# A change to a kernel

A Trainium2 kernel in raw Bass. Each change is traced through the code before it is run; then its result is given, and at the end why.

## The inputs

From the reference program:

~~~python
D_MODEL = 1024
BATCH = 1
SEQ = 256
DEPTH = 2
N_A = DEPTH // 2
N_B = DEPTH - N_A
LRU_WIDTH = D_MODEL
LRU_HEADS = 8
LRU_BLOCK = LRU_WIDTH // LRU_HEADS
LRU_CONV = 4
LRU_C = 8.0
N_HEADS = 8
HEAD_DIM = D_MODEL // N_HEADS
Q_BLOCK = 128
D_FF = 3 * D_MODEL
FFN_CONV = 3
DN_ALPHA = (2 * DEPTH) ** 0.25
DN_BETA = (8 * DEPTH) ** -0.25
LN_EPS = 1e-5
GRID_W = 64
CTX_LEN = 256
A_GROUPS = 4
A_GROUP_DIM = 128
A_WIDTH = A_GROUPS * A_GROUP_DIM
B_WIDTH = 512
CONV_WIDTH = 31
CONV_PAD = (CONV_WIDTH - 1) // 2
AB_IN = A_WIDTH + 2 * B_WIDTH
AB_MIX = A_WIDTH + B_WIDTH
C_HEADS = 4
C_KV_HEADS = 2
C_GROUP = C_HEADS // C_KV_HEADS
C_HEAD_DIM = 128
C_WIDTH = C_HEADS * C_HEAD_DIM
C_KV_WIDTH = C_KV_HEADS * C_HEAD_DIM
D_HEADS = 4
D_NOPE = 128
D_ROPE = 64
D_V = 128
Q_LORA = 384
KV_LORA = 256
D_WIDTH = D_HEADS * D_V
CD_IN = C_WIDTH + 2 * C_KV_WIDTH + Q_LORA + KV_LORA + D_ROPE
CD_MIX = C_WIDTH + D_WIDTH
ROPE_THETA = 10000.0
N_GROUPS = 4
EXPERTS_PER_GROUP = 8
TOP_K = 2
def setup_inputs(seed=0):
    out = dict(first_inputs(seed))
    for name, value in second_inputs(seed + 1).items():
        if name != "x":
            out[name + "_2"] = value
    return out
def setup_inputs(seed=0):
    import zlib
    import numpy as np
    out = dict(_drawn_inputs(seed))
    spreads = {}
    factors = {'lru_b_in': 3.617,
     'lru_conv_b': 4.266,
     'lru_b_gates': 8.0,
     'lru_b_out': 6.014,
     'ffn_conv_b': 6.565,
     'ctx_2': 3.014,
     'norm_mix_g_2': 3.889,
     'conv_b_2': 7.22,
     'conv_norm_g_2': 5.1,
     'q_norm_g_2': 8.0,
     'k_norm_g_2': 8.0,
     'cq_norm_g_2': 8.0,
     'ckv_norm_g_2': 8.0,
     'router_grp_b_2': 8.0,
     'router_exp_b_2': 5.64}
    for name, (base, spread) in spreads.items():
        noise = np.random.default_rng([zlib.crc32(name.encode()), seed]).standard_normal(out[name].shape)
        drawn = base * np.exp(spread * noise) if base else spread * noise
        out[name] = __import__('jax').numpy.asarray(drawn.astype(out[name].dtype))
    for name, factor in factors.items():
        out[name] = (out[name] * factor).astype(out[name].dtype)
    return out
~~~

## The kernel

This version passes the check below. Parts that the changes do not touch are left out, as marked.

~~~python
from contextlib import ExitStack
import numpy as np
import concourse.bass as bass
from concourse import mybir
ALU = mybir.AluOpType
ACT = mybir.ActivationFunctionType
AX = mybir.AxisListType
F32 = mybir.dt.float32
BF16 = mybir.dt.bfloat16
I32 = mybir.dt.int32
ds = bass.ds
P = 128
D = 1024
KT = D // P
S = 256
# ... lines 16 to 23 left out
MSLOTS = 6
ALPHA = (2 * 2) ** 0.25
LN_EPS = 1e-5
RMS_EPS = 1e-6
NMOD = 6
NE = 32
NG = 4
EFF = 512
B = 64
NTOK = [2 * S, S]
NBLK = [2 * (((2 * n + NE * B) // B + 1) // 2) for n in NTOK]
# ... lines 35 to 37 left out
VEC = {}
_at = 0
for _name, _cols in [
# ... lines 41 to 44 left out
    ("ckv_g", 2), ("final_g", 8),
]:
    VEC[_name] = _at
    _at += _cols
NVEC = _at
TAB = {}
_at = 0
# ... lines 52 to 58 stand in the diff
NTAB = _at
def tables():
    t = np.zeros((P, NTAB), np.float32)
    p = np.arange(P)
    put = lambda name, a: t.__setitem__((slice(0, a.shape[0]), slice(TAB[name], TAB[name] + a.shape[1])), a)
    put("ident", np.eye(P))
    put("suffix", (p[:, None] >= p[None, :]).astype(np.float64))
# ... lines 66 to 76 left out
    for name, dim in (("c", 128), ("d", 64)):
        nf = dim // 4
        inv = (np.float32(10000.0) ** (-np.arange(nf, dtype=np.float32) / np.float32(nf))).astype(np.float32)
        a = np.concatenate([inv[:, None] * row[None], inv[:, None] * col[None]], 0).astype(np.float64)
        cos, sin = np.repeat(np.cos(a), 2, 0), np.repeat(np.sin(a), 2, 0)
        sin[0::2] *= -1
        put("cos_" + name, cos)
# ... lines 84 to 90 stand in the diff
    def __init__(self, eng, sem):
        self.eng, self.sem, self.n, self.turn, self.per, self.start = eng, sem, 0, None, 0, 0
    def mark(self, ins):
        self.n += 1
        ins.then_inc(self.sem, 1)
        return self.n
    def wait(self, n):
        if self.turn is None:
            self.eng.wait_ge(self.sem, n)
        else:
            self.eng.wait_ge(self.sem, self.turn * self.per + n)
    def __call__(self, ins):
        self.wait(self.mark(ins))
    def loop(self, turn, per):
        self.turn, self.per, self.start = turn, per, self.n
    def end_loop(self, turns=None):
        assert self.n - self.start == self.per, (self.n - self.start, self.per)
        self.turn = None
        if turns is not None:
            self.n = self.start + self.per * turns
def build(nc, a, upto=99):
    ctx = ExitStack()
    with ctx:
        def sb(name, shape, dt=F32):
            return ctx.enter_context(nc.sbuf_tensor(name, shape, dt))
# ... lines 116 to 119 left out
        ring = sb("ring", [P, MSLOTS, KT * CH])
        X = sb("X", [P, KT, N2])
        H = sb("H", [P, KT, N2])
        S1 = sb("S1", [P, KT, N2])
        S2 = sb("S2", [P, KT, N2])
        S3 = sb("S3", [P, KT, N2])
        vec = sb("vec", [P, NVEC])
        tab = sb("tab", [P, NTAB])
        std = sb("std", [P, 2, N2])
        modv = sb("modv", [P, 2, 48, 2])
        gsv = sb("gsv", [P, 4, KT, 2])
        cs = sb("cs", [P, 16])
        sp = sb("sp", [P, 8, 8])
        rw = sb("rw", [P, 2, KT, 36])
        rb = sb("rb", [1, 2, 36])
# ... lines 135 to 143 stand in the diff
            return tab[0:rows, TAB[name] + off:TAB[name] + off + n]
        def vc(name, i=0, n=1):
            return vec[:, VEC[name] + i:VEC[name] + i + n]
        ident, ones = tabv("ident", P), tabv("ones", P)
        def flat(t):
            return t[:, :, :].rearrange("p a n -> p (a n)")
        def part(t, off, *dims):
            n = int(np.prod(dims))
            v = flat(t)[:, off:off + n]
            if len(dims) == 2:
                return v.rearrange("p (a b) -> p a b", a=dims[0])
            if len(dims) == 3:
# ... lines 156 to 164 stand in the diff
        slot_of, nth, prev, _users = [], [], [], {}
        def add(name, sources, slots):
            c0[name] = len(chunks)
            for src, s_ in zip(sources, slots, strict=True):
                c = len(chunks)
# ... lines 170 to 195 left out
            return ring[:, s, 0:k * n].rearrange("p (k n) -> p k n", k=k)
        w_landed = sems("w_landed", SLOTS)
        full, free = sems("bank_full", 4), sems("bank_free", 4)
        u0, n_units = {}, 0
# ... lines 200 to 206 stand in the diff
            n_units += n
        def bank(u, n=2 * S):
            return T[:, u % 4, 0:n]
        def pair(u):
            return T[:, u % 4, :].rearrange("p (a n) -> p a n", a=2)
        def take(pe, u):
            if u >= 4:
                pe.wait_ge(free[u % 4], u // 4)
        def got(eng, u):
            eng.wait_ge(full[u % 4], u // 4 + 1)
        def read(eng, u):
            eng.wait_ge(free[u % 4], u // 4 + 1)
# ... lines 219 to 247 left out
        ln_std, ln_nrm, x_ready = sem("ln_std"), sem("ln_nrm"), sem("x_ready")
# ... lines 249 to 252 left out
        gs_ready = sem("gs_ready")
        n_sq, n_ms, n_std, n_nrm, h_ready = sem("n_sq"), sem("n_ms"), sem("n_std"), sem("n_nrm"), sem("h_ready")
        cv_ready, cv_used = sem("cv_ready"), sem("cv_used")
        yc_ready, yn_ready, yb_ready = sem("yc_ready"), sem("yn_ready"), sem("yb_ready")
# ... lines 257 to 265 stand in the diff
        block = ctx.enter_context(nc.Block())
        N_CONST, N_LATE = 2, 5
        att_order, att_u = pipelined(NH, u0["att"])
        so_order, so_u = pipelined(16, u0["soft"])
        def turns(eng, l):
            n = [eng.value_load(plan[0:1, j, 0:1], min_val=1, max_val=NBLK[j] // 2) for j in range(l + 1)]
            return (0, n[0]) if l == 0 else (n[0], n[0] + n[1])
        def turn_of_layer(i, t0, l):
            return i if l == 0 else nc.s_assert_within(i - t0, 0, NBLK[l] // 2 - 1, skip_runtime_bounds_check_because=
                                                       "the loop runs from t0 over at most that many turns")
        ybr, xp, xbr, gi, gr, av = (part(S1, 0, 8, S), part(S1, 2048, 8, S), part(S2, 0, 8, S),
                                    part(S2, 2048, 8, S), part(S3, 0, 8, S), part(S3, 2048, 8, S))
        m2, uu, hs = part(H, 0, 8, S), part(H, 2048, 8, S), part(S1, 2048, 8, S)
        hy, lo = part(S3, 0, 8, S), part(S2, 2048, 8, S)
        lns, lxc, lsq = part(H, 0, 8, S), part(S3, 2048, 8, S), part(S3, 0, 8, S)
        hab, gT = part(S1, 0, 2, 2, S), part(S1, 1024, 2, S)
        macc = part(S1, 1536, 2, 2, CH)
        kT, vv, qT, oT = part(S1, 0, 8, S), part(S1, 2048, 2, D), part(S2, 0, 8, S), part(S2, 2048, 8, S)
        zs, ze, zl, zw = part(S3, 0, 2, 512), part(S3, 1024, 2, 512), part(S3, 2048, 2, 512), part(S3, 3072, 2, 512)
# ... lines 285 to 292 stand in the diff
        kn, vD = part(S3, 0, 4, 512), part(S3, 2048, 4, 512)
        rtmp = part(H, 0, 4, 512)
        pp, pt, oo = part(H, 0, 2, 512), part(H, 1024, 2, 512), part(H, 2048, 8, S)
        def kt8(t, k, n=S):
            return t[:, k, 0:n]
        TT = [NTOK[l] // P for l in range(2)]
        nsq0 = [0, 4, 6, 10, 14, 18]
        ACT_F = ACT.Identity
        @block.sync
        def _(sp_):
            def released(c, i=0):
                for l in range(2):
                    j = c - c0[f"ffn{l}"]
                    if 0 <= j < 5 * NJ:
                        t = j // 5
                        if j % 5 < 2:
                            sp_.wait_ge(f_full, i * 8 + (24 * l + 4 * t + 4))
                        elif j % 5 < 4:
                            sp_.wait_ge(mod_acc_ready, i * 4 + (2 * NJ * l + 2 * t + j % 5 - 1))
                        else:
                            sp_.wait_ge(g_used, i * 8 + (24 * l + 4 * t + 6))
                        return
                u = last_unit[c]
                sp_.wait_ge(full[u % 4], u // 4 + 1)
            def static(c):
# ... lines 318 to 321 left out
                sp_.dma_start(slot(c, k, n), src).then_inc(w_landed[slot_of[c]], 16)
            def ffn(l):
                base = c0[f"ffn{l}"]
# ... lines 325 to 328 left out
                def load(i, p, j, peeled=False):
# ... lines 330 to 337 left out
                    sp_.dma_start(slot(c, src.shape[1], src.shape[2]), src).then_inc(w_landed[slot_of[c]], 16)
# ... lines 339 to 349 left out
            def moe(l):
# ... lines 351 to 353 left out
                def load(m, w):
                    src = w.rearrange("e (k p) n -> p (e k) n", p=P)
                    sp_.dma_start(mslot(m, src.shape[1], src.shape[2]), src).then_inc(r["landed"][m], 16)
                for j in range(3):
                    load(j, weights[j][l][0:1])
                sp_.wait_ge(r["planned"], l + 1)
                t0, t1 = turns(sp_, l)
                def expert(i, at, s):
                    e = sp_.value_load(plan[0:1, l, ds(at * 2 + (1 + s), 1)], min_val=0, max_val=NE - 1)
                    for j, w in enumerate(weights):
                        if j < 2:
                            sp_.wait_ge(r["m_full"], 2 * i + (s + 1))
# ... lines 366 to 373 stand in the diff
                    for s in range(2):
                        expert(i, at, s)
                if l == 0:
                    sp_.wait_ge(r["y_full"], t1 * 2 + 2)
                    for t in range(TT[0]):
                        sp_.wait_ge(r["cg"][t], 32)
# ... lines 380 to 391 left out
            sp_.wait_ge(s_out, 16)
        @block.tensor
        def _(pe):
            def landed(c):
                pe.wait_ge(w_landed[slot_of[c]], 16 * nth[c])
            def dense(c, n_tiles, rhs, u, width, k_tiles=KT, n=CH, m0=0):
                w = slot(c, k_tiles, n)
                per = 512 // width
                for m in range(n_tiles):
# ... lines 401 to 406 left out
                    if m % per == per - 1 or m == n_tiles - 1:
                        ins.then_inc(full[(u + m // per) % 4], 1)
# ... lines 409 to 421 left out
            def ffn(l):
                base = c0[f"ffn{l}"]
# ... lines 424 to 429 left out
                with pe.Fori(0, NJ // 2) as i:
                  for p in range(2):
                    ca, cb, cd = (base + 5 * p + j for j in (0, 1, 4))
# ... lines 433 to 447 left out
                    pe.wait_ge(w_landed[slot_of[cb]], i * 16 + 16 * nth[cb])
# ... lines 449 to 475 left out
            def route(l):
                tt = TT[l]
                for t in range(tt):
                    for hf in range(2):
# ... lines 480 to 484 left out
                        ins.then_inc(full[u % 4], 1)
# ... lines 486 to 493 left out
                ins.then_inc(full[u % 4], 1)
                pe.wait_ge(r["m_ready"], l + 1)
# ... lines 496 to 502 left out
                ins.then_inc(full[u % 4], 1)
                u += 1
                take(pe, u)
                for t in range(tt):
                    ins = pe.matmul(bank(u)[:, 0:NE], ones, m_[:, t, :], start=(t == 0), stop=(t == tt - 1))
                ins.then_inc(full[u % 4], 1)
            def experts(l):
                pe.wait_ge(r["planned"], l + 1)
                t0, t1 = turns(pe, l)
                if l == 0:
                    pe.sem_inc(r["m_full"], 2)
# ... lines 514 to 524 stand in the diff
                        pe.wait_ge(r["landed"][3 * s], 16 * i + 16)
                        pe.wait_ge(r["landed"][3 * s + 1], 16 * i + 16)
                        pe.wait_ge(r["xT"], i + (l + 2))
                        for k in range(KT):
                            for c in range(2):
                                ins = pe.matmul(T[c * B:(c + 1) * B, s, :].rearrange("p (a n) -> p a n", a=2),
                                                xgT[:, k, s * B:(s + 1) * B],
                                                ring[:, 3 * s:3 * s + 2, k * CH + c * 256:k * CH + (c + 1) * 256],
                                                start=(k == 0), stop=(k == KT - 1))
                        ins.then_inc(r["m_full"], 1)
                        if s == 1:
                            turn_tokens(i + 1)
                        pe.wait_ge(r["hm"], 2 * i + (s + 1))
                        for j in range(2):
                            ins = pe.transpose(T[:, 2, j * P:(j + 1) * P], hm[:, s, j * P:(j + 1) * P], ident)
                        ins.then_inc(r["hT_full"], 1)
                        pe.wait_ge(r["landed"][3 * s + 2], 16 * i + 16)
                        pe.wait_ge(r["m_act"], 2 * i + (s + 1))
                        pe.wait_ge(r["hT"], 2 * i + (s + 1))
# ... lines 544 to 549 left out
                        ins.then_inc(r["y_full"], 1)
            def combine(l):
                tt = TT[l]
                pe.wait_ge(r["cb"], 4 + 2 * l)
                per = 4 // tt
                for k in range(KT):
# ... lines 556 to 562 left out
                    if k % per == per - 1:
                        ins.then_inc(full[u % 4], 1)
# ... lines 565 to 570 left out
            for h in range(8):
# ... lines 572 to 577 left out
                ins.then_inc(full[u % 4], 1)
# ... lines 579 to 587 left out
            if upto >= 2:
# ... lines 589 to 592 left out
                for j in range(2):
                    c = c0["kv"] + 2 + j
                    landed(c)
                    for t in range(2):
# ... lines 597 to 601 left out
                        ins.then_inc(full[u % 4], 1)
# ... lines 603 to 607 left out
                for what, h in att_order:
# ... lines 609 to 626 left out
                    ins.then_inc(full[u % 4], 1)
# ... lines 628 to 636 left out
            if upto >= 4:
# ... lines 638 to 645 left out
                for g in range(4):
                    for st in range(2):
# ... lines 648 to 652 left out
                        ins.then_inc(full[u % 4], 1)
                for g in range(4):
# ... lines 655 to 663 left out
                    ins.then_inc(full[u % 4], 1)
# ... lines 665 to 677 left out
            if upto >= 6:
# ... lines 679 to 685 left out
                for t in range(4):
# ... lines 687 to 691 left out
                    if t % 2 == 1:
                        ins.then_inc(full[(u + 4 + t // 2) % 4], 1)
# ... lines 694 to 696 left out
                landed(c + 3)
                dense(c + 3, 1, lambda k: H[:, k, :], u + 9, N2, n=192)
                take(pe, u + 10)
                for k in range(KT):
                    ins = pe.matmul(bank(u + 10)[0:64, :], slot(c + 3, KT, 192)[:, k, P:192], H[:, k, :],
# ... lines 702 to 727 stand in the diff
                wq = slot(c, 3, 768)
                for h in range(4):
                    if h % 2 == 0:
                        take(pe, u + h // 2)
                    for k in range(3):
                        ins = pe.matmul(pair(u + h // 2)[:, h % 2, :], wq[:, k, h * 192:h * 192 + P], cq[:, k, :],
                                        start=(k == 0), stop=(k == 2))
                    if h % 2 == 1:
                        ins.then_inc(full[(u + h // 2) % 4], 1)
                for h in range(4):
# ... lines 738 to 742 left out
                    if h % 2 == 1:
                        ins.then_inc(full[(u + 2 + h // 2) % 4], 1)
                u, c = u0["ukv"], c0["ukv"]
                landed(c)
                pe.wait_ge(cd_n, 2)
                wk = slot(c, 2, D)
                for h in range(4):
# ... lines 750 to 753 left out
                    ins.then_inc(full[(u + h) % 4], 1)
                for t in range(4):
                    take(pe, u + 4 + t)
                    for k in range(2):
                        ins = pe.matmul(bank(u + 4 + t).rearrange("p (h d) -> p h d", h=4),
                                        ckv[:, k, t * P:(t + 1) * P],
# ... lines 760 to 765 stand in the diff
                    take(pe, u + j)
                    rhs = part(S2, 2560 + 512 * j, 512)[0:64, :] if j < 2 else kr[0:64, 0:S]
                    pe.matmul(bank(u + j, 512 if j < 2 else S)[0:64, :], tabv("swap", 64, rows=64), rhs,
                              start=True, stop=True).then_inc(full[(u + j) % 4], 1)
                pe.wait_ge(cd_rot, 2)
                read(pe, u0["ukv"] + 7)
                for what, n in so_order:
# ... lines 773 to 793 left out
                    ins.then_inc(full[u % 4], 1)
# ... lines 795 to 807 left out
        def _(act):
            own = Chain(act, act_own)
            A = nc.scalar.activation
            def layer_norm(i):
                for j in range(4):
                    if j == 0:
                        act.wait_ge(ln_xc, i + 1)
                    A(lsq[:, 2 * j:2 * j + 2, :], lxc[:, 2 * j:2 * j + 2, :], ACT.Square).then_inc(ln_sq, 1)
                act.wait_ge(ln_var, i + 1)
                A(std[:, 0, 0:S], T[:, 7, 0:S], ACT.Sqrt, scale=1.0 / D, bias=LN_EPS).then_inc(ln_std, 1)
                for k in range(KT):
                    act.wait_ge(ln_nrm, 8 * i + k + 1)
                    A(x1[:, k, :], lns[:, k, :], ACT_F, bias=vc("ln_b", 8 * i + k)).then_inc(x_ready, 1)
            def ffn(l):
                with act.Fori(0, NJ // 2) as i:
                    for t, m in ((t, t % 4) for t in range(8)):
                        for h in range(2):
                            cw = 3 * 48 * l + 2 * 48 + 24 * h + t
                            cb = 48 * l + 24 * h + t
# ... lines 827 to 829 left out
                            A(hab[:, m % 2, h, :], T[:, m % 2, h * S:(h + 1) * S], ACT_F,
                              scale=vec[:, ds(i * 8 + (VEC["ffn_conv_w"] + cw), 1)],
                              bias=vec[:, ds(i * 8 + (VEC["ffn_conv_b"] + cb), 1)]).then_inc(f_id, 1)
                        act.wait_ge(f_conv, i * 8 + (24 * l + t + 3))
                        A(hab[:, m % 2, 0, :], hab[:, m % 2, 0, :], ACT.Gelu_apprx_tanh).then_inc(f_gelu, 1)
            def norm(r, src, k_tiles=KT, n=N2, sq=S1, off=0, wait=None, shift=None):
                for j in range(k_tiles // 2):
                    if wait is not None:
                        wait(2 * j + 1)
                    A(sq[:, off + 2 * j:off + 2 * j + 2, 0:n], src[:, 2 * j:2 * j + 2, 0:n],
                      ACT.Square).then_inc(n_sq, 1)
                act.wait_ge(n_ms, r + 1)
                A(std[:, 0, 0:n], T[:, 7, 0:n], ACT.Sqrt, scale=1.0 / (k_tiles * P), bias=RMS_EPS).then_inc(n_std, 1)
                if shift is not None:
                    l, w, q = shift
                    streams = n // S
                    for k in range(KT):
                        act.wait_ge(n_nrm, 8 * q + k + 1)
                        for v in range(streams):
                            ins = A(H[:, k, v * S:(v + 1) * S], H[:, k, v * S:(v + 1) * S], ACT_F,
                                    bias=modv[:, l, 24 * w + k, v:v + 1])
                        ins.then_inc(h_ready, 1)
            def evac(u, out, n=512, rows=P, in_=None, scale=1.0, func=ACT_F, bias=0.0):
                got(act, u)
                A(out, bank(u, n)[0:rows, :] if in_ is None else in_, func, scale=scale, bias=bias)\
                    .then_inc(free[u % 4], 1)
            def route(l):
                tt = TT[l]
# ... lines 858 to 860 left out
                act.wait_ge(r["ge"], l + 1)
                A(rt[:, 512:512 + 5 * tt], rt[:, 512:512 + 5 * tt], ACT.Exp).then_inc(r["gx"], 1)
            def experts(l):
                nc.scalar.preload_act_table(ACT.Silu)
                act.wait_ge(r["planned"], l + 1)
                t0, t1 = turns(act, l)
                if l == 0:
                    for s in range(2):
                        act.sem_inc(r["y_st"][s], 32)
                    act.sem_inc(r["m_act"], 2)
                with act.Fori(t0, t1) as i:
                    at = turn_of_layer(i, t0, l)
                    for s in range(2):
                        act.wait_ge(r["m_full"], 2 * i + (s + 3))
                        A(sg[:, s, :], T[:, s, 0:256], ACT.Silu).then_inc(r["sg"], 1)
                        act.wait_ge(r["y_st"][s], 32 * i + 32)
                        act.wait_ge(r["y_full"], 2 * i + (s + 3))
                        A(yb[:, s, :], T[:, 4 + s, :], ACT.Copy).then_inc(r["m_act"], 1)
                        act.wait_ge(r["m_act"], 2 * i + (s + 3))
                        for n in range(2):
                            act.dma_start(y_rows[ds(at * (2 * B) + s * B, B), n * 512:(n + 1) * 512],
                                          yb[n * B:(n + 1) * B, s, :]).then_inc(r["y_st"][s], 16)
                for s in range(2):
                    act.wait_ge(r["y_st"][s], t1 * 32 + 32)
                act.sem_inc(r["y_all"], 1)
            act.dma_start(x1, a["xT"].rearrange("(k p) n -> p k n", p=P)).then_inc(s_const, 16)
# ... lines 887 to 890 left out
            A(sp[:, 1, :], sp[:, 0, :], ACT.Exp, scale=-1.0).then_inc(s_sp, 1)
            act.wait_ge(s_const, 16 * N_CONST)
            A(cs[:, :], vc("c", 0, 16), ACT.Sigmoid).then_inc(s_cs, 1)
# ... lines 894 to 910 left out
            for k in range(8):
                A(av[:, k, :], gr[:, k, :], ACT.Exp, scale=sp[:, 6, k:k + 1])
                A(m2[:, k, :], gr[:, k, :], ACT.Exp, scale=sp[:, 7, k:k + 1]).then_inc(a_ready, 1)
            act.wait_ge(m2_ready, 1)
            A(m2[:, :, :], m2[:, :, :], ACT.Sqrt).then_inc(mult_ready, 1)
# ... lines 916 to 925 left out
            if upto >= 2:
# ... lines 927 to 931 left out
                for h in range(NH + 2):
                    if h < NH:
# ... lines 934 to 939 left out
                        A(ze[:, h % 2, :], ze[:, h % 2, :], ACT.Ln, bias=1.0).then_inc(at_ln, 1)
                    if 1 <= h <= NH:
                        act.wait_ge(at_e, h)
                        A(zw[:, (h - 1) % 2, :], zw[:, (h - 1) % 2, :], ACT.Exp).then_inc(at_w0, 1)
# ... lines 944 to 949 left out
            if upto >= 4:
# ... lines 951 to 956 left out
                def conv_products(taps):
                    for t in taps:
                        out = S3[:, 4 + t % 4, :] if t else S3[:, 3, :]
                        if t >= 5:
                            act.wait_ge(cv_used, t - 4)
                        A(out.rearrange("p (a n) -> p a n", a=2), U[:, 3, :, t:t + S], ACT_F, scale=vc("conv_w", 4 * t + 3),
                          bias=vc("conv_b", 3) if t == 0 else 0.0).then_inc(cv_ready, 1)
# ... lines 964 to 975 left out
                norm(1, S3, 4, sq=S1, off=4, wait=lambda k: act.wait_ge(yc_ready, 2))
                for m in range(4):
                    act.wait_ge(yn_ready, m + 1)
                    A(S3[:, m, :], S3[:, m, :], ACT.Silu).then_inc(yb_ready, 1)
                norm(2, X, sq=S2, wait=lambda k: read(act, u0["out_ab"] + k), shift=(0, 1, 1))
# ... lines 981 to 983 left out
            if upto >= 6:
                norm(3, X, sq=S2, wait=lambda k: read(act, u0["comb0"] + k), shift=(1, 0, 2))
                u = u0["in_cd"]
                for j in range(2):
                    evac(u + j, part(S1, 512 * j, 512))
                for j in range(2):
                    evac(u + 2 + j, qk[:, 2 + j, :])
                for j in range(2):
                    evac(u + 4 + j, part(S1, 2048 + 512 * j, 512))
                evac(u + 6, part(S1, 3072, 512))
                evac(u + 7, part(S1, 3584, 256), n=256)
# ... lines 995 to 1010 stand in the diff
                for j in range(2):
                    evac(u + 2 + j, part(S2, 2560 + 512 * j, 512)[0:64, :], rows=64)
                u = u0["ukv"]
                for j in range(4):
                    evac(u + j, kn[:, j, :])
                for j in range(4):
                    evac(u + 4 + j, vD[:, j, :])
                for n in range(16 + 2):
                    if n < 16:
                        h = n // 2
                        scale = float(P) ** -0.5 if h < 4 else 192.0 ** -0.5
# ... lines 1022 to 1025 left out
                        A(pp[:, n % 2, :], bank(so_u["a", n]), ACT.Exp, scale=scale, bias=rt[:, 2 * n:2 * n + 1],
                          accum_out=rt[:, 64 + 2 * n:65 + 2 * n]).then_inc(free[so_u["a", n] % 4], 1)
# ... lines 1028 to 1030 left out
                norm(4, X, n=S, wait=lambda k: read(act, u0["out_cd"] + k // 2), shift=(1, 1, 3))
            if upto >= 7:
                route(1)
                experts(1)
                norm(5, X, n=S, sq=S2, wait=lambda k: read(act, u0["comb1"] + k // 2))
        @block.vector
        def _(dve):
            own = Chain(dve, dve_own)
            V = nc.vector
            STT = V.scalar_tensor_tensor
# ... lines 1041 to 1058 left out
            def ffn(l):
                base = c0[f"ffn{l}"]
                if l == 0:
                    dve.sem_inc(f_conv, 2)
                    dve.sem_inc(g_ready, 2)
                    dve.sem_inc(mod_out, 1)
# ... lines 1065 to 1131 left out
            def route(l):
                tt = TT[l]
                for t in range(tt):
                    u = u0[f"rows{l}"] + 2 * t + 1
                    got(dve, u)
                    V.tensor_copy(hrow[:, t, 512:1024], bank(u)).then_inc(free[u % 4], 1)
# ... lines 1138 to 1140 left out
                ge, gap = v3(512, 4), v3(512 + 4 * tt, 1)
# ... lines 1142 to 1145 left out
                iota = lambda w: tab[:, TAB["iota"]:TAB["iota"] + w].unsqueeze(1).to_broadcast([P, tt, w])
# ... lines 1147 to 1169 left out
                V.tensor_tensor(M, oh1, oh2, ALU.add).then_inc(r["m_ready"], 1)
                V.tensor_tensor(gap, m2_, m1, ALU.subtract).then_inc(r["ge"], 1)
                dve.wait_ge(r["gx"], l + 1)
# ... lines 1173 to 1180 left out
                V.tensor_copy(cnt, bank(u + 1, NE)).then_inc(free[(u + 1) % 4], 1)
# ... lines 1182 to 1191 left out
                V.tensor_tensor(tmp, bank(u, n).rearrange("p (t e) -> p t e", t=tt),
                                st.unsqueeze(1).to_broadcast([P, tt, NE]), ALU.add).then_inc(free[u % 4], 1)
# ... lines 1194 to 1196 left out
                own(V.tensor_reduce(gm, oh1, AX.X, ALU.add))
                own(V.tensor_reduce(gi_, oh2, AX.X, ALU.add))
                own(V.tensor_copy(dst[:, 0:tt, 0:1], gm))
                V.tensor_copy(dst[:, 0:tt, 1:2], gi_).then_inc(r["dest"], 1)
                nb_ = NBLK[l]
# ... lines 1202 to 1208 stand in the diff
                own(V.tensor_scalar(fl[:, 1:nb_ + 1], fl[:, 1:nb_ + 1], float(NE - 1), None, ALU.min))
                own(V.tensor_scalar(cmp_[:, 0, 0:nb_ // 2], io[:, 0:nb_ // 2], 2.0, ends[0:1, NE - 1:NE], ALU.mult,
                                    ALU.is_lt))
                own(V.tensor_reduce(fl[:, 0:1], cmp_[:, 0, 0:nb_ // 2], AX.X, ALU.add))
                V.tensor_copy(plan[0:1, l, 0:nb_ + 1], fl).then_inc(r["planned"], 1)
            def tmp_th(nth):
                return rt[:, 384:384 + NE * nth].rearrange("p (e j) -> p e j", e=NE)
            def experts(l):
                dve.wait_ge(r["planned"], l + 1)
# ... lines 1218 to 1234 stand in the diff
                w1, w2 = v3(740), v3(744)
                g0, g1 = part(S1, 0, 4, D), part(S2, 0, 4, D)
                for t in range(tt):
                    dve.wait_ge(r["cg"][t], 32 * (l + 1))
                    own(V.tensor_scalar(g0[:, t, :], g0[:, t, :], w1[:, t:t + 1], None, ALU.mult))
                    STT(out=g0[:, t, :], in0=g1[:, t, :], scalar=w2[:, t:t + 1], in1=g0[:, t, :],
                        op0=ALU.mult, op1=ALU.add).then_inc(r["cb"], 1)
# ... lines 1242 to 1268 left out
            V.tensor_tensor(cs[:, :], cs[:, :], vc("c", 0, 16), ALU.mult).then_inc(s_cs, 1)
# ... lines 1270 to 1300 left out
            if upto >= 2:
# ... lines 1302 to 1307 left out
                mask = tabv("mask", 512)
                for h in range(NH + 1):
# ... lines 1310 to 1318 left out
                    if h >= 1:
                        b = (h - 1) % 2
                        dve.wait_ge(at_w0, h)
                        V.tensor_tensor(zw[:, b, :], zw[:, b, :], mask, ALU.mult).then_inc(at_w, 1)
# ... lines 1323 to 1337 left out
            if upto >= 4:
# ... lines 1339 to 1345 left out
                dve.sem_inc(gs_ready, 1)
# ... lines 1347 to 1369 left out
                dve.sem_inc(yc_ready, 1)
# ... lines 1371 to 1379 left out
                norm(2, lambda k, v: gsv[:, 1, k, v:v + 1])
            if upto >= 5:
                route(0)
                experts(0)
# ... lines 1384 to 1406 stand in the diff
                    got(dve, u + j)
                    x_ = part(S1, 512 * j, 2, S) if j < 2 else qk[:, 2:4, 0:S]
                    t1 = rtmp[:, j, :].rearrange("p (a n) -> p a n", a=2)
                    cos = tabv("cos_c", S).unsqueeze(1).to_broadcast([P, 2, S])
                    sin = tabv("sin_c", S).unsqueeze(1).to_broadcast([P, 2, S])
                    ins = V.tensor_tensor(t1, pair(u + j), sin, ALU.mult)
# ... lines 1413 to 1420 left out
                for j in range(3):
# ... lines 1422 to 1424 left out
                    t1 = rtmp[0:64, 3, 0:w * S].rearrange("p (a n) -> p a n", a=w)
# ... lines 1426 to 1436 left out
                for n in range(16 + 1):
                    if n < 16:
                        scale = float(P) ** -0.5 if n // 2 < 4 else 192.0 ** -0.5
# ... lines 1440 to 1467 left out
        def _(pool):
            own = Chain(pool, pool_own)
            pool.wait_ge(s_tab, 16)
            for dst_, src in (
                (X[:, :, S:N2], a["ctxT"].rearrange("(k p) n -> p k n", p=P)),
                (rw[:, 0], a["router_w"][0].rearrange("(k p) n -> p k n", p=P)),
                (rw[:, 1], a["router_w"][1].rearrange("(k p) n -> p k n", p=P)),
# ... lines 1475 to 1485 stand in the diff
            y_init = y_rows.rearrange("(q p b) (a n) -> q p (b a) n", q=4, p=P, n=CH // 2)
            for q in range(4):
                pool.dma_start(y_init[q], zv.unsqueeze(1).to_broadcast([P, y_init.shape[2], CH // 2]))\
                    .then_inc(r["zeroed"], 16)
            if upto >= 4:
                for t in range(1, CONV):
                    pool.wait_ge(cv_ready, t + 1)
                    ins = pool.tensor_tensor(S3[:, 3, :], S3[:, 3, :], S3[:, 4 + t % 4, :], ALU.add)
# ... lines 1494 to 1533 stand in the diff
                    for k in range(2):
                        pool.indirect_dma_start(g[k][:, t, :], None, y_rows,
                                                bass.IndirectOffsetOnAxis(ap=dst[:, t, k:k + 1], axis=0))\
                            .then_inc(r["cg"][t], 16)
            if upto >= 5: moe(0)
# ... lines 1539 to 1584 left out
~~~

## The check

Each version is built for the chip and then run in the instruction-level simulator with its race detector on. The run must end, and the outputs must be finite and agree with the reference within bounds. A version can fail by a data race, a semaphore race, a deadlock, NaN or inf, wrong values, a read of memory that it has not written, or a refusal by the build. The simulator fills memory that was never written with NaN and refuses most reads of bytes that still belong to an earlier tile.

## Change 1, to the kernel above

~~~diff
--- before.py
+++ after.py
@@ -52,7 +52,7 @@
 for _name, _cols in [
     ("ident", 128), ("suffix", 128), ("before", 128), ("ones", 128), ("swap", 128), ("dft_d", 256),
     ("cos_l", 512), ("sin_l", 512), ("cos_c", 256), ("sin_c", 256), ("cos_d", 256), ("sin_d", 256),
-    ("mask", 512), ("iota", 64), ("thresh", 8),
+    ("mask", 512), ("iota", 128), ("thresh", 8),
 ]:
     TAB[_name] = _at
     _at += _cols
@@ -84,7 +84,7 @@
         put("sin_" + name, sin)
     k = np.arange(S).reshape(2, P).T
     put("mask", (k[:, :, None] < l[None, None, :]).astype(np.float64).reshape(P, 2 * S))
-    put("iota", np.tile(np.arange(64), (P, 1)).astype(np.float64))
+    put("iota", np.tile(p, (P, 1)).astype(np.float64))
     put("thresh", np.tile(np.arange(8) * B, (P, 1)).astype(np.float64))
     return t
 class Chain:
@@ -135,9 +135,6 @@
         zb = sb("zb", [P, CH], BF16)
         rt = sb("rt", [P, 1024])
         dst = sb("dst", [P, 4, 2], I32)
-        tok = sb("tok", [P, 4], I32)
-        zi = sb("zi", [P, NBLK[0] // 2 + 1], I32)
-        ix = sb("ix", [P, 1], I32)
         plan = sb("plan", [1, 2, 64], I32)
         T = ctx.enter_context(nc.psum_tensor("T", [P, 8, 512], F32))
         def tabv(name, n, off=0, rows=P):
@@ -156,9 +153,7 @@
                 return v.rearrange("p (a b c) -> p a b c", a=dims[0], b=dims[1])
             return v
         x1 = X[:, :, 0:S]
-        h_rows = [nc.dram_tensor(f"h_rows{l}", (NTOK[l], D), F32, kind="Internal").ap() for l in range(2)]
         y_rows = nc.dram_tensor("y_rows", (max(NBLK) * B, D), F32, kind="Internal").ap()
-        row_tok = [nc.dram_tensor(f"row_tok{l}", ((NBLK[l] + 2) * B, 1), I32, kind="Internal").ap() for l in range(2)]
         def cols(w, n0, n):
             return w[:, n0:n0 + n].rearrange("(k p) n -> p k n", p=P)
         chunks, c0 = [], {}
@@ -200,7 +195,7 @@
         for name, n in [("lru_in", 8), ("gates", 8), ("lru_out", 4), ("k", 4), ("v", 4), ("q", 4),
                         ("att", 3 * NH), ("attn_out", 4), ("in_ab", 12), ("dft1", 8), ("dft2", 4), ("out_ab", 8),
                         ("rows0", 8), ("logit0", 1), ("rank0", 2), ("comb0", 8),
-                        ("in_cd", 11), ("ss", 6), ("rope_c", 3), ("uq", 4), ("ukv", 8), ("rope_d", 3),
+                        ("in_cd", 11), ("ss", 6), ("uq", 4), ("ukv", 8), ("rope_c", 3), ("rope_d", 3),
                         ("soft", 48), ("out_cd", 4),
                         ("rows1", 4), ("logit1", 1), ("rank1", 2), ("comb1", 4)]:
             u0[name] = n_units
@@ -257,9 +252,9 @@
         act_own, dve_own, pool_own = sem("act_own"), sem("dve_own"), sem("pool_own")
         s_out = sem("s_out")
         r = {k: sem(k) for k in (
-            "rows_st", "ge", "gx", "m_ready", "dest", "planned", "zeroed", "scat", "m_full", "sg", "hm", "hT_full", "hT", "xT", "tr",
-            "y_full", "m_act", "gathers", "y_all", "cb", "xg", "ixl")}
-        for k, n in (("landed", MSLOTS), ("y_st", 2), ("cg", 4)):
+            "ge", "gx", "m_ready", "dest", "planned", "zeroed", "m_full", "sg", "hm", "hT_full", "hT", "xT", "tr",
+            "y_full", "m_act", "oh", "xT_all", "y_all", "cb")}
+        for k, n in (("landed", MSLOTS), ("y_st", 2), ("cg", 4), ("oh_own", 2)):
             r[k] = sems(k, n)
         cd_sq, cd_qk, cd_n, cd_rot = sem("cd_sq"), sem("cd_qk"), sem("cd_n"), sem("cd_rot")
         so_m, so_n = sem("so_m"), sem("so_n")
@@ -285,8 +280,9 @@
         U = part(S2, 0, 4, 2, S + 2 * PADC)
         fa = part(H, 0, 4, 4, 256)
         hrow = part(S2, 0, 4, D)
-        xg, yb = part(S3, 0, D), part(S3, 1024, 2, 512)
+        yb = part(S3, 1024, 2, 512)
         xgT, sg, hm, hT = part(S1, 0, 8, P), part(S1, 1024, 2, 256), part(S1, 1536, 2, 256), part(S1, 2048, 2, 256)
+        onehot = part(S1, 2560, 4, P)
         qk, vC, cq = part(S1, 0, 4, 512), part(S1, 2048, 4, 256), part(S1, 3072, 3, S)
         ckv, kr, qn, qr = part(S2, 0, 2, 512), part(S2, 1024, 512), part(S2, 1536, 4, S), part(S2, 2560, 4, S)
         cdsq, cdr = part(S3, 0, 4, 512), part(H, 2048, 4, 512)
@@ -366,8 +362,6 @@
                         else:
                             sp_.wait_ge(r["y_full"], 2 * i + (s + 1))
                         load(3 * s + j, w[l][ds(e, 1)])
-                sp_.wait_ge(r["xg"], 16 * t0 + 16 * (1 + l))
-                sp_.wait_ge(r["planned"], l + 1)
                 expert(t0, 0, 1)
                 with sp_.Fori(t0 + 1, t1) as i:
                     at = turn_of_layer(i, t0, l)
@@ -514,11 +508,16 @@
                     pe.sem_inc(r["y_full"], 2)
                 def turn_tokens(i):
                     pe.wait_ge(r["xT"], i + (l + 1))
-                    pe.wait_ge(r["xg"], i * 16 + 16 * (1 + l))
+                    pe.wait_ge(r["oh"], i + (l + 1))
                     for k in range(KT):
-                        ins = pe.transpose(T[:, 6 + k // 4, (k % 4) * P:(k % 4 + 1) * P],
-                                           xg[:, k * P:(k + 1) * P], ident)
+                        for t in range(TT[l]):
+                            ins = pe.matmul(T[:, 6 + k // 4, (k % 4) * P:(k % 4 + 1) * P],
+                                            hrow[:, t, k * P:(k + 1) * P], onehot[:, t, :],
+                                            start=(t == 0), stop=(t == TT[l] - 1))
                     ins.then_inc(r["tr"], 1)
+                for j in range(1, 5):
+                    if 2 * TT[l] >= j:
+                        read(pe, u0[f"rows{l}"] + 2 * TT[l] - j)
                 turn_tokens(t0)
                 with pe.Fori(t0, t1) as i:
                     for s in range(2):
@@ -702,26 +701,20 @@
                                     start=(k == 0), stop=(k == KT - 1))
                 ins.then_inc(full[(u + 10) % 4], 1)
                 u = u0["ss"]
+                take(pe, u)
                 pe.wait_ge(cd_sq, 1)
+                for k in range(3):
+                    ins = pe.matmul(bank(u, S), ones, part(S3, 2048, 3, S)[:, k, :], start=(k == 0), stop=(k == 2))
+                ins.then_inc(full[u % 4], 1)
+                take(pe, u + 1)
+                for k in range(2):
+                    ins = pe.matmul(bank(u + 1), ones, part(S3, 3072, 2, 512)[:, k, :], start=(k == 0), stop=(k == 1))
+                ins.then_inc(full[(u + 1) % 4], 1)
+                pe.wait_ge(cd_sq, 2)
                 for j in range(4):
-                    take(pe, u + j)
-                    pe.matmul(bank(u + j), ones, cdsq[:, j, :], start=True, stop=True).then_inc(full[(u + j) % 4], 1)
-                take(pe, u + 4)
-                pe.wait_ge(cd_sq, 2)
-                for k in range(3):
-                    ins = pe.matmul(bank(u + 4, S), ones, part(S3, 2048, 3, S)[:, k, :], start=(k == 0), stop=(k == 2))
-                ins.then_inc(full[(u + 4) % 4], 1)
-                take(pe, u + 5)
-                for k in range(2):
-                    ins = pe.matmul(bank(u + 5), ones, part(S3, 3072, 2, 512)[:, k, :], start=(k == 0), stop=(k == 1))
-                ins.then_inc(full[(u + 5) % 4], 1)
-                u = u0["rope_c"]
-                pe.wait_ge(cd_qk, 1)
-                for j in range(3):
-                    take(pe, u + j)
-                    rhs = qk[:, j, :] if j < 2 else qk[:, 2:4, 0:S]
-                    out = bank(u + j) if j < 2 else pair(u + j)
-                    pe.matmul(out, tabv("swap", P), rhs, start=True, stop=True).then_inc(full[(u + j) % 4], 1)
+                    take(pe, u + 2 + j)
+                    pe.matmul(bank(u + 2 + j), ones, cdsq[:, j, :], start=True, stop=True)\
+                        .then_inc(full[(u + 2 + j) % 4], 1)
                 u, c = u0["uq"], c0["uq"]
                 landed(c)
                 pe.wait_ge(cd_n, 1)
@@ -760,6 +753,13 @@
                                         wk[:, k, :].rearrange("p (h d) -> p h d", h=4)[:, :, P:256],
                                         start=(k == 0), stop=(k == 1))
                     ins.then_inc(full[(u + 4 + t) % 4], 1)
+                u = u0["rope_c"]
+                pe.wait_ge(cd_qk, 1)
+                for j in range(3):
+                    take(pe, u + j)
+                    rhs = qk[:, j, :] if j < 2 else qk[:, 2:4, 0:S]
+                    out = bank(u + j) if j < 2 else pair(u + j)
+                    pe.matmul(out, tabv("swap", P), rhs, start=True, stop=True).then_inc(full[(u + j) % 4], 1)
                 u = u0["rope_d"]
                 read(pe, u0["uq"] + 3)
                 for j in range(3):
@@ -995,16 +995,15 @@
                 for j in range(2):
                     evac(u + 8 + j, ckv[:, j, :])
                 evac(u + 10, kr[0:64, :], rows=64)
-                read(act, u + 3)
-                A(flat(S3)[:, 0:2048], flat(S1)[:, 0:2048], ACT.Square).then_inc(cd_sq, 1)
                 read(act, u + 10)
                 A(part(S3, 2048, 768), part(S1, 3072, 768), ACT.Square)
                 A(part(S3, 3072, 1024), part(S2, 0, 1024), ACT.Square).then_inc(cd_sq, 1)
+                A(flat(S3)[:, 0:2048], flat(S1)[:, 0:2048], ACT.Square).then_inc(cd_sq, 1)
                 u = u0["ss"]
+                evac(u, std[:, 0, 0:S], n=S, func=ACT.Sqrt, scale=1.0 / 384, bias=RMS_EPS)
+                evac(u + 1, std[:, 1, :], func=ACT.Sqrt, scale=1.0 / 256, bias=RMS_EPS)
                 for j in range(4):
-                    evac(u + j, cdr[:, j, :], func=ACT.Sqrt, scale=1.0 / P, bias=RMS_EPS)
-                evac(u + 4, std[:, 0, 0:S], n=S, func=ACT.Sqrt, scale=1.0 / 384, bias=RMS_EPS)
-                evac(u + 5, std[:, 1, :], func=ACT.Sqrt, scale=1.0 / 256, bias=RMS_EPS)
+                    evac(u + 2 + j, cdr[:, j, :], func=ACT.Sqrt, scale=1.0 / P, bias=RMS_EPS)
                 u = u0["uq"]
                 for j in range(2):
                     evac(u + j, part(S2, 1536 + 512 * j, 512))
@@ -1202,7 +1201,8 @@
                 cmp_ = flat(H)[0:1, 0:nb_ * NE].rearrange("p (b e) -> p b e", b=nb_)
                 io = tab[0:1, TAB["iota"]:TAB["iota"] + nb_]
                 fl = rt[0:1, 880:880 + nb_ + 1]
-                dve.wait_ge(r["rows_st"], 16 * (l + 1))
+                for j in range(1, 3):
+                    read(dve, u0[f"rows{l}"] + 2 * tt - j)
                 own(V.tensor_tensor(cmp_, ends[0:1, :].unsqueeze(1).to_broadcast([1, nb_, NE]),
                                     io.unsqueeze(2).to_broadcast([1, nb_, NE]), ALU.is_le))
                 own(V.tensor_reduce(fl[:, 1:nb_ + 1].unsqueeze(2), cmp_, AX.X, ALU.add))
@@ -1218,17 +1218,32 @@
                 t0, t1 = turns(dve, l)
                 if l == 0:
                     dve.sem_inc(r["xT"], 1)
+                oh_own = Chain(dve, r["oh_own"][l])
+                rel = rt[:, 720:728]
+                def rows(i):
+                    for t in range(TT[l]):
+                        oh = onehot[:, t, :]
+                        oh_own(V.tensor_scalar(oh, tabv("iota", P), rel[:, t:t + 1], None, ALU.is_equal))
+                        ins = STT(out=oh, in0=tabv("iota", P), scalar=rel[:, 4 + t:5 + t], in1=oh, op0=ALU.is_equal,
+                                  op1=ALU.add)
+                    ins.then_inc(r["oh"], 1)
                 def tokens(i):
                     dve.wait_ge(r["tr"], i + (l + 1))
                     V.tensor_copy(part(S1, 0, 2, 512), T[:, 6:8, :]).then_inc(r["xT"], 1)
+                rows(t0)
                 tokens(t0)
                 with dve.Fori(t0, t1) as i:
+                    oh_own.loop(turn_of_layer(i, t0, l), 1 + TT[l])
+                    oh_own(V.tensor_scalar(rel, rel, -float(P), None, ALU.add))
+                    rows(i + 1)
                     for s in range(2):
                         dve.wait_ge(r["sg"], 2 * i + (s + 1))
                         V.tensor_tensor(hm[:, s, :], sg[:, s, :], T[:, s, 256:512], ALU.mult).then_inc(r["hm"], 1)
                         dve.wait_ge(r["hT_full"], 2 * i + (s + 1))
                         V.tensor_copy(hT[:, s, :], T[:, 2, 0:256]).then_inc(r["hT"], 1)
                     tokens(i + 1)
+                dve.wait_ge(r["xT"], t1 + (l + 2))
+                dve.sem_inc(r["xT_all"], 1)
             def combine(l):
                 tt = TT[l]
                 v3 = lambda off: rt[:, off:off + tt]
@@ -1384,23 +1399,23 @@
                 combine(0)
             if upto >= 6:
                 norm(3, lambda k, v: gsv[:, 2, k, v:v + 1])
-                read(dve, u0["ss"] + 3)
+                read(dve, u0["ss"] + 1)
+                own(V.reciprocal(std[:, 0, 0:S], std[:, 0, 0:S]))
+                for k in range(3):
+                    ins = STT(out=cq[:, k, :], in0=cq[:, k, :], scalar=vc("cq_g", k), in1=std[:, 0, 0:S],
+                              op0=ALU.mult, op1=ALU.mult)
+                ins.then_inc(cd_n, 1)
+                own(V.reciprocal(std[:, 1, :], std[:, 1, :]))
+                for k in range(2):
+                    ins = STT(out=ckv[:, k, :], in0=ckv[:, k, :], scalar=vc("ckv_g", k), in1=std[:, 1, :],
+                              op0=ALU.mult, op1=ALU.mult)
+                ins.then_inc(cd_n, 1)
+                read(dve, u0["ss"] + 5)
                 own(V.reciprocal(cdr, cdr))
                 own(STT(out=part(S1, 0, 1024), in0=part(S1, 0, 1024), scalar=vc("q_g"), in1=part(H, 2048, 1024),
                         op0=ALU.mult, op1=ALU.mult))
                 STT(out=part(S1, 1024, 1024), in0=part(S1, 1024, 1024), scalar=vc("k_g"), in1=part(H, 3072, 1024),
                     op0=ALU.mult, op1=ALU.mult).then_inc(cd_qk, 1)
-                read(dve, u0["ss"] + 5)
-                own(V.reciprocal(std[:, 0, 0:S], std[:, 0, 0:S]))
-                own(V.reciprocal(std[:, 1, :], std[:, 1, :]))
-                for k in range(3):
-                    ins = STT(out=cq[:, k, :], in0=cq[:, k, :], scalar=vc("cq_g", k), in1=std[:, 0, 0:S],
-                              op0=ALU.mult, op1=ALU.mult)
-                ins.then_inc(cd_n, 1)
-                for k in range(2):
-                    ins = STT(out=ckv[:, k, :], in0=ckv[:, k, :], scalar=vc("ckv_g", k), in1=std[:, 1, :],
-                              op0=ALU.mult, op1=ALU.mult)
-                ins.then_inc(cd_n, 1)
                 u = u0["rope_c"]
                 dve.wait_ge(cd_qk, 1)
                 for j in range(3):
@@ -1475,11 +1490,6 @@
                 (rb[:, 0], a["router_b"][0:1]), (rb[:, 1], a["router_b"][1:2]),
             ):
                 pool.dma_start(dst_, src).then_inc(s_late, 16)
-            own(pool.memset(zi[:, :], 0))
-            for l in range(2):
-                pool.dma_start(row_tok[l].rearrange("(p b) o -> p (b o)", p=P), zi[:, 0:NBLK[l] // 2 + 1])\
-                    .then_inc(r["zeroed"], 16)
-            own(pool.iota(tok[:, :], pattern=[[P, 4]], base=0, channel_multiplier=1))
             pool.wait_ge(s_zero, 1)
             pool.wait_ge(x_ready, 32)
             zv = zb[:, :].bitcast(F32)
@@ -1494,40 +1504,14 @@
                     if t < CONV - 1:
                         ins.then_inc(cv_used, 1)
                         pool.wait_ge(cv_used, t)
+                        pool.wait_ge(cv_used, t)
                     else:
                         ins.then_inc(yc_ready, 1)
             def moe(l):
                 tt = TT[l]
-                for j in (2, 1):
-                    read(pool, u0[f"rows{l}"] + 2 * tt - j)
-                pool.dma_start(h_rows[l].rearrange("(t p) n -> p t n", p=P), hrow[:, 0:tt, :])\
-                    .then_inc(r["rows_st"], 16)
-                pool.wait_ge(r["zeroed"], 16 * 6)
+                pool.wait_ge(r["zeroed"], 16 * 4)
                 pool.wait_ge(r["dest"], l + 1)
-                for t in range(tt):
-                    for k in range(2):
-                        pool.indirect_dma_start(row_tok[l], bass.IndirectOffsetOnAxis(ap=dst[:, t, k:k + 1], axis=0),
-                                                tok[:, t:t + 1], None).then_inc(r["scat"], 16)
-                pool.wait_ge(r["scat"], 128 + 64 * l)
-                pool.wait_ge(r["rows_st"], 16 * (l + 1))
-                pool.wait_ge(r["planned"], l + 1)
-                t0, t1 = turns(pool, l)
-                def gather(i, at):
-                    pool.dma_start(ix[:, :], row_tok[l][at, :]).then_inc(r["ixl"], 16)
-                    pool.wait_ge(r["ixl"], i * 16 + 16 * (1 + l))
-                    pool.sem_inc(r["gathers"], 1)
-                    pool.indirect_dma_start(xg, None, h_rows[l], bass.IndirectOffsetOnAxis(ap=ix[:, 0:1], axis=0))\
-                        .then_inc(r["xg"], 16)
-                if l == 1:
-                    pool.wait_ge(r["tr"], t0 + 1)
-                    pool.sem_inc(r["gathers"], 1)
-                gather(t0, slice(0, P))
-                with pool.Fori(t0, t1) as i:
-                    at = turn_of_layer(i, t0, l)
-                    pool.wait_ge(r["tr"], i + (l + 1))
-                    gather(i + 1, ds(at * P + P, P))
-                pool.wait_ge(r["xT"], t1 + (l + 2))
-                pool.sem_inc(r["gathers"], 1)
+                pool.wait_ge(r["xT_all"], l + 1)
                 pool.wait_ge(r["y_all"], l + 1)
                 g = [part(S1, 0, 4, D), part(S2, 0, 4, D)]
                 for t in range(tt):
~~~

### Trace

1. The hunks, in order.
 - `iota` grows from 64 to 128 columns, in `TAB` and in `tables()`.
 - SBUF `tok`, `zi`, `ix` and DRAM `h_rows`, `row_tok` go.
 - PSUM units `rope_c` move behind `ukv`.
 - Semaphores `rows_st`, `scat`, `gathers`, `xg`, `ixl` go; `oh`, `xT_all`, `oh_own[2]` come.
 - `xg` (S3 0..1024) goes; `onehot` takes S1 2560..3072.
 - SP drops two waits before `expert(t0, 0, 1)`.
 - PE `turn_tokens` uses one-hot matmuls into banks 6 and 7, with four added reads of row units.
 - PE, ACT and DVE reorder `ss`; PE moves `rope_c`.
 - DVE waits on two row units instead of `rows_st`, and builds one-hots from `rel = rt[:, 720:728]`.
 - Pool loses the zero fill, scatter and gather; `zeroed` becomes 64; one `cv_used` wait is doubled.

2. Iota table. `np.tile(p, (P, 1))` is 128 by 128, and `put` sizes its slice from the array. `thresh` follows by offset. Older readers take the first `w` or `nb_` columns, whose values stay 0, 1, 2. The table adds 256 bytes per partition; `zi` (NBLK[0] = 48, so 25 words = 100 bytes), `tok` (16) and `ix` (4) give back 120. By these sizes alone the growth is 136 bytes; the total cannot be formed, since lines that NVEC and some buffers' sizes rest on are left out.

3. What the one-hot computes. `onehot[p, t, c]` is (rel[t] == c) + (rel[4+t] == c). The matmul has `hrow[:, t, k*P:(k+1)*P]` stationary and the one-hot moving, so it outputs hrow.T @ onehot: 128 features by 128 rows, the layout the transpose of `xg` gave. Rows without a token become 0. Output is 128 fp32 columns, inside one bank. Could a `start` in the same bank spoil an earlier k? The Trainium skill's PSUM page says `first_mm` clears the written bits of the bank but not data; each k finishes its `TT[l]` matmuls before the next begins, so no open partial sum is lost.

4. Source of `rel`. Does rt 720..727 hold destination rows? `own(V.tensor_reduce(gm, oh1, ...))` and the `gi_` line write them, and `dst` copies both. The lines placing `gm` and `gi_` are left out. Neighbouring `w1, w2 = v3(740), v3(744)` use fixed four-column spacing, consistent with 720 and 724, but that is not proof. In layer 1 only two columns of each half are read. If 720 is right, layer 0 has written all eight, so subtracting over eight reads written bytes.

5. Rel by turn. Layer 0, i = 0: `rows(0)` uses rel unshifted for rows 0..127. In the body rel drops by 128, then `rows(1)` matches rows 128..255. At i = t1-1 the last build is for t1, whose tokens nobody multiplies. Layer 1 starts with fresh reductions. Values stay exact small integers in fp32.

6. The `oh_own` chain. Layer 0 has TT = 4: `rows(t0)` leaves n = 4. In turn 0 the subtraction is mark 5, waiting 0*5+5; the four compares are 6..9. In turn 1 the subtraction is the tenth increment and waits 1*5+5 = 10. Layer 1 has its own semaphore, per = 3, and turn i-t0: turn 0 waits 3, turn 1 waits 6. Counts agree. `end_loop` is not called, and this Chain is not used afterward. Each STT follows the wait on the compare it reads. The subtraction precedes its readers by a completed wait.

7. `oh`, `tr`, `xT`. Layer 0: `oh` is 1 after `rows(0)`, PE waits 0+1. In body i DVE brings `oh` to i+2 and `turn_tokens(i+1)` waits i+2. Layer 1: n0+1 stand from before, `rows(t0)` makes n0+2, PE waits t0+2. `xT` starts at 1; after `tokens(t1)` it is t1+2, the value DVE waits for; layer 1 ends at t1+3, again t1+l+2. May `rows(i+1)` overwrite a one-hot still being read? `tokens(i)` has already waited `tr` at i+l+1, which rides on the last matmul of `turn_tokens(i)`; TensorE matmuls complete in program order, as the Trainium skill states on its TensorE page. That closes the write-after-read.

8. Cycle? DVE does `rows(i+1)` before waiting on `sg`, needing only work already finished. PE reaches `turn_tokens(i+1)` after the s = 1 matmuls, with `xT` at i+l+2 given by `tokens(i)`. No loop forms.

9. `hrow` before PE reads it. DVE evacuates odd units; the even ones are presumably ACT's, in lines left out. PE reads units 2*TT-1 to 2*TT-4, one per rotating bank, so each bank's last row evacuation is complete and earlier ones precede it. For layer 1 this is all four units. The same waits free banks 0 to 3 from ACT before expert matmuls; DVE's logit and rank reads precede `planned`.

10. Overwrite of `hrow` and `onehot`. Pool gathers into S1 and S2. It waits `xT_all`, sent after the last `xT`, itself after the last `tr`; and `y_all`, after all `y_full`. Expert reads of `xgT`, `hm`, `hT` are therefore done as well. `zeroed` now has exactly the four `y_init` DMAs, 64. The S1 range 2560..3072 held squares or `vC` earlier; their matmul readers precede the norm and route that DVE has waited through.

11. DVE's new reads before `cmp_` in H. The last row unit's evacuation implies PE finished its row transposes of H; logits were consumed earlier by DVE itself. `rows_st` protected no other printed H access.

12. SP. Without `xg`, slots 3..5 load once `m_full` reaches 2*t0+2. `planned` is waited before `turns`, after every static matmul whose results led to the plan. The second `planned` wait was a repeat. Nothing is exposed.

13. `ss` order. ACT waits for unit u+10, its own last evacuation, which covers qk, cq and ckv. Cq and ckv squares post `cd_sq` 1; qk squares post 2. PE matches, then units u+2..u+5 take `cdsq`. ACT evacuates u, u+1 into `std`, then four into `cdr`. DVE reads u+1 for std and u+5 for cdr. `cd_n` 1 and 2 still mean cq and ckv. ACT writes `kn` over `cdsq` only after evacuating u+5, so PE is done with it.

14. `rope_c`. The unit list is ss, uq, ukv, rope_c, rope_d, and PE issues in that order. `take` for rope_c needs ukv 5..7 and ukv 4's bank sequence, freed by ACT without DVE. DVE reaches `got` of rope_c after posting `cd_n` 2 and `cd_qk`, so PE can get there. Its rtmp and cdr halves of H do not overlap.

15. The doubled `cv_used` wait repeats a satisfied value: harmless.

16. Weighing. No printed line gives a fault. The riskiest new access is PE's read of `onehot` against DVE's rewrite, closed by `dve.wait_ge(r["tr"], i + (l + 1))` ahead of the next `rows`. Remaining doubt lies in the unseen placement of `gm` and `gi_`, and in the SBUF total. The forecast is a pass.

Verdict before the run: it passes the check (chance of passing: 83 in 100).

### Result

The version failed with a data race.

~~~text
RaceCondition: Single-core race (core 0)
WRITE(y_rows) without proper synchronization with prior op WRITE(y_rows) that updates zeroed to 16, but this WRITE only waited on zeroed >= 0. Both are SDMA packets (numbered per (queue, engine) ring, over the whole run, in the order their producers registered them): prior is packets on SWDGE queue 0 (qPoolDynamic) engines 0,1,2,3,4,5,6,7,8,9,10,11,12,13,14,15 (#5 on engine 0); current is packets on HWDGE queue of Activation (qActDynamicHW) engines 0,1,2,3,4,5,6,7,8,9,10,11,12,13,14,15 (#3 on engine 0): different DMA queues, and nothing but a waited semaphore orders packets across queues. Reme [cut]
Prior Instruction I-7323 :  PL DMACopy wait:S[x_ready]>=32 out=[dt.float32@y_rows_set:[[256, 3072], [1, 1], [1, 256]]] in=[dt.float32@zb_set:[[256, 128], [0, 24], [1, 256]]] queue=qPoolDynamic mode=Copy oob_is_err=True cce_op=AluOpType.bypass single_packet=False ant_dge_precooked=False  update:S[zeroed]+=16
Current Instruction I-4329 : ACT DMACopy out=[dt.float32@y_rows_set:R[Activation_tmp_4327][[1024, 64], [1, 512]], R64[Activation_bcreg1_lo:Activation_bcreg1_hi]] in=[dt.float32@S3_set+1024:[[4096, 64], [1, 512]], R64[Activation_bcreg1_lo:Activation_bcreg1_hi]] queue=qActDynamicHW mode=Copy oob_is_err=True cce_op=AluOpType.bypass single_packet=False ant_dge_precooked=False  update:S[y_st0]+=16
~~~

## Why change 1 failed

Another version passed the same check. Against the failing version (the hunks that bear on the fault; 2 others are left out):

~~~diff
--- before.py
+++ after.py
@@ -868,6 +868,7 @@
                     for s in range(2):
                         act.sem_inc(r["y_st"][s], 32)
                     act.sem_inc(r["m_act"], 2)
+                act.wait_ge(r["zeroed"], 16 * 4)
                 with act.Fori(t0, t1) as i:
                     at = turn_of_layer(i, t0, l)
                     for s in range(2):
~~~

The message names the pair: Pool's first `y_init[q]` zero fill, which raises `zeroed` to 16, and ACT's `act.dma_start(y_rows[...], yb[...])`, which raises `y_st0`. They overlap in `y_rows`, one on `qPoolDynamic`, the other on `qActDynamicHW`.

In the passing kernel ACT did not wait on `zeroed` either. Pool waited `r["zeroed"], 16 * 6` (two `row_tok` fills and four `y_init` fills), then scattered and gathered `xg`. PE waited on `xg` inside `turn_tokens`, and its matmuls led through `m_full` and `y_full` to ACT. Change 1 feeds PE from `hrow` and `onehot`, so the chain no longer passes through Pool's wait on `zeroed`. Pool's remaining wait, `16 * 4`, only precedes its final gathers. ACT therefore writes having waited on `zeroed >= 0`.

The repair's `act.wait_ge(r["zeroed"], 16 * 4)` before ACT's loop is a cure: 64 means all four fills have landed.

The deciding rule stands in the message and in the Trainium skill's DMA page: the queues themselves do not order DMAs on different queues; a wait on the earlier DMA's completion semaphore does. A chip is open to the same harm, since a late zero could erase an expert row. Pool issues the fills before its convolution adds, so they likely land early, but nothing guarantees it; not run.

The trace in hindsight. Step 10 stopped short: "`zeroed` now has exactly the four `y_init` DMAs, 64." The recount is right, but it covers only Pool, the later reader of `y_rows`. The step never asked who else writes `y_rows` and what orders that writer after the fills; ACT's expert stores were not visited.

Step 7 checked the new `oh`, `tr` and `xT` counts, and step 12 ended "Nothing is exposed" after looking only at SP's weight loads. Neither asked what the deleted `pe.wait_ge(r["xg"], ...)` had carried besides the token rows. Following it back in the removed lines gives `xg`, the gather, `scat`, then `pool.wait_ge(r["zeroed"], 16 * 6)`. Following ACT's printed loop forward shows waits on `m_full`, `y_st`, `y_full` and `m_act`, none of which now depends in layer 0 on Pool's wait on `zeroed`.

Step 16 thus ranked the `onehot` rewrite as the riskiest access and missed the store to `y_rows`; its "No printed line gives a fault" was false, since ACT's printed loop has no wait on `zeroed`. Two details beside the fault were also wrong. In step 12, only slots 3 and 4 wait on `m_full`; slot 5 (`j` = 2) waits on `y_full`. In step 14, the `take` calls of `rope_c` wait for the units four before them, which are `ukv` 4, 5 and 6, not 7.

To carry over. When a change deletes an engine's stage from a semaphore chain, list every wait that stage made and, for each buffer those waits guarded, check that every later writer as well as reader still reaches the guard by another path.
